# A change to a kernel

A Trainium2 kernel in raw Bass. Each change is traced through the code before it is run; then its result is given, and at the end why.

## The inputs

From the reference program:

~~~python
D_MODEL = 1024
BATCH = 1
SEQ = 1024
DEPTH = 2
DEC_BATCH = 8
DEC_SEQ = 1
PAST_LEN = 2048
PAGE_SIZE = 128
N_A = DEPTH // 2
N_B = DEPTH - N_A
GLA_HEADS = 4
GLA_DK = D_MODEL // 2 // GLA_HEADS
GLA_DV = (3 * D_MODEL // 4) // GLA_HEADS
GLA_QK = GLA_HEADS * GLA_DK
GLA_V = GLA_HEADS * GLA_DV
GLA_RANK = 16
GLA_TAU = 16.0
GLA_CHUNK = 64
HEAD_DIM = 64
DIL_KV_HEADS = 4
DIL_PAIRS = ((128, 1), (512, 4), (2048, 16))
N_GROUPS = len(DIL_PAIRS)
WIN_MAX = max(w for w, _ in DIL_PAIRS)
B_Q = N_GROUPS * DIL_KV_HEADS * HEAD_DIM
B_KV = DIL_KV_HEADS * HEAD_DIM
MEM_TOKENS = 256
MEM_HEADS = 4
MEM_Q = MEM_HEADS * HEAD_DIM
A_SPLITS = [GLA_QK, 2 * GLA_QK, 2 * GLA_QK + GLA_V, 2 * GLA_QK + 2 * GLA_V,
            2 * GLA_QK + 2 * GLA_V + GLA_RANK]
A_IN = 2 * GLA_QK + 2 * GLA_V + GLA_RANK + MEM_Q
A_OUT = GLA_V + MEM_Q
B_IN = B_Q + MEM_Q
B_OUT = B_KV + MEM_Q
D_FF = -(-8 * D_MODEL // (3 * 256)) * 256
ROPE_THETA = 10000.0
EPS = 1e-6
def setup_inputs(seed: int = 0) -> dict:
    key = jax.random.key(seed)
    ks = iter(jax.random.split(key, 32))
    def nrm(shape, scale):
        return jax.random.normal(next(ks), shape, jnp.float32) * scale
    def gain(shape):
        return 1.0 + nrm(shape, 0.05)
    win_rows = min(WIN_MAX, PAST_LEN)
    return {
        "x_prompt": nrm((BATCH, SEQ, D_MODEL), 1.0),
        "x_sample": nrm((DEC_BATCH, DEC_SEQ, D_MODEL), 1.0),
        "state_gla": nrm((N_A, DEC_BATCH, GLA_HEADS, GLA_DK, GLA_DV), 0.5),
        "cache_win_k": nrm((DEC_BATCH, win_rows, DIL_KV_HEADS, HEAD_DIM), 1.0),
        "cache_win_v": nrm((DEC_BATCH, win_rows, DIL_KV_HEADS, HEAD_DIM), 1.0),
        "cache_mem_k": nrm((DEPTH, DEC_BATCH, MEM_TOKENS, MEM_HEADS, HEAD_DIM), 1.0),
        "cache_mem_v": nrm((DEPTH, DEC_BATCH, MEM_TOKENS, MEM_HEADS, HEAD_DIM), 1.0),
        "mem_prompt": nrm((BATCH, MEM_TOKENS, D_MODEL), 1.0),
        "norm1": gain((DEPTH, D_MODEL)),
        "norm2": gain((DEPTH, D_MODEL)),
        "a_w_in": nrm((N_A, D_MODEL, A_IN), D_MODEL ** -0.5),
        "a_w_gate2": nrm((N_A, GLA_RANK, GLA_QK), GLA_RANK ** -0.5),
        "a_b_gate": nrm((N_A, GLA_QK), 0.1),
        "a_g_onorm": gain((N_A, GLA_DV)),
        "a_w_out": nrm((N_A, A_OUT, D_MODEL), A_OUT ** -0.5),
        "kv_norm": gain((D_MODEL,)),
        "w_kv": nrm((D_MODEL, 2 * B_KV), D_MODEL ** -0.5),
        "g_k": gain((HEAD_DIM,)),
        "b_w_in": nrm((N_B, D_MODEL, B_IN), D_MODEL ** -0.5),
        "b_g_q": gain((N_B, HEAD_DIM)),
        "b_w_out": nrm((N_B, B_OUT, D_MODEL), B_OUT ** -0.5),
        "mem_norm": gain((DEPTH, D_MODEL)),
        "w_mem_kv": nrm((DEPTH, D_MODEL, 2 * MEM_Q), D_MODEL ** -0.5),
        "g_mem_q": gain((DEPTH, HEAD_DIM)),
        "g_mem_k": gain((DEPTH, HEAD_DIM)),
        "w_ffn_gu": nrm((DEPTH, D_MODEL, 2 * D_FF), D_MODEL ** -0.5),
        "w_ffn_down": nrm((DEPTH, D_FF, D_MODEL), D_FF ** -0.5),
    }
def setup_inputs(seed=0):
    import zlib
    import numpy as np
    out = dict(_drawn_inputs(seed))
    spreads = {}
    factors = {'b_g_q': 8.0, 'g_mem_q': 8.0}
    for name, (base, spread) in spreads.items():
        noise = np.random.default_rng([zlib.crc32(name.encode()), seed]).standard_normal(out[name].shape)
        drawn = base * np.exp(spread * noise) if base else spread * noise
        out[name] = __import__('jax').numpy.asarray(drawn.astype(out[name].dtype))
    for name, factor in factors.items():
        out[name] = (out[name] * factor).astype(out[name].dtype)
    return out
~~~

## The kernel

This version passes the check below. Parts that the changes do not touch are left out, as marked.

~~~python
from contextlib import ExitStack
import numpy as np
import concourse.bass as bass
from concourse import mybir
F32 = mybir.dt.float32
F32R = mybir.dt.float32r
BF16 = mybir.dt.bfloat16
U8 = mybir.dt.uint8
ACT = mybir.ActivationFunctionType
ALU = mybir.AluOpType
AX = mybir.AxisListType
P = 128
D = 1024
KT = D // P
SEQ, NB = 1024, 8
T = SEQ + NB
CH = T // 3
NCH = 3
MEM = 256
HD = 64
H = 4
# ... lines 22 to 24 left out
JFF = FF // (2 * P)
# ... lines 26 to 31 left out
NA_IN = 23
B_M, B_K, B_Q, B_V = range(0, 2), range(2, 4), range(4, 10), range(10, 12)
NB_IN = 12
NB_NORM = 30
U_MEM = 0
U_AIN = U_MEM + 8
U_AOUT = U_AIN + NA_IN
U_FFA = U_AOUT + KT
U_KV = U_FFA + 6 * JFF
U_BOUT = U_KV + NB_IN
U_FFB = U_BOUT + 4
NUNIT = U_FFB + 6 * JFF
G_N1, G_N2, G_KV, G_MN = 0, 16, 32, 40
G_MQ, G_MK, G_Q, G_K, G_ON, G_BIAS = 56, 58, 60, 61, 62, 64
NG = 68
def chunk(c):
    return slice(c * CH, (c + 1) * CH)
# ... lines 49 to 51 left out
def tiles_by_chunk(t0):
    return [(t, c) for t in range(t0) for c in range(NCH)] + [(t, c) for c in range(NCH) for t in range(t0, KT)]
def last_added(order, c):
    return order.index((KT - 1 if c < NCH - 1 else KT - 2, c))
def added_before(order, m):
    return sum(1 for i in range(m) if order[i][0] > 0 and i < len(order) - 1 and i != last_added(order, order[i][1]))
# ... lines 58 to 70 left out
def turned_pieces(rows, g, c):
    lo, n = c * CH, min(CH, SEQ - c * CH)
    out = []
    if g == 1:
        for nb in range(2):
            a, b = max(lo, 512 * nb), min(lo + n, 512 * nb + 512)
            if a < b:
                into = rows[:, 512 * nb:512 * nb + 512].rearrange("p (r m) -> p r m", r=4)[:, :, (a - 512 * nb) // 4:(b - 512 * nb) // 4]
                out.append((into, lambda v, a=a, b=b: v[:, a - lo:b - lo].rearrange("p (m r) -> p r m", r=4)))
    else:
        into = rows[:, 0:SEQ].rearrange("p (c m) -> p c m", c=8)[:, :, lo // 8:(lo + n) // 8]
# ... lines 82 to 86 left out
    before = {0: blk - 1 if blk >= 1 else None, 1: blk - 4 if blk >= 4 else None, 2: None}[g]
# ... lines 88 to 94 left out
def trunk_program(nc, x_d, mem_d, w_d, cst_d, lvl_d, tri_d, gain_d, gate2_d, rope_d, state_d,
# ... lines 96 to 98 left out
    with ctx:
# ... lines 100 to 127 left out
        O_L = O_C + 18144
        sq = at("sq", [P, KT, CH], O_L)
# ... lines 130 to 217 left out
        banks = [bank(i) for i in range(8)]
# ... lines 219 to 223 left out
        s_whi, s_wlo, s_wused = sem("w_hi_made"), sem("w_split"), sem("w_used")
# ... lines 225 to 238 left out
        s_res = sem("residual_added")
        s_tsq, s_tacc = sem("tile_squares"), sem("tile_squares_added")
# ... lines 241 to 244 left out
        s_df, s_ex, s_mu, s_ss, s_cp, s_sz, s_kt, s_kv, s_st, s_go, s_oe = (sem("gla_" + n) for n in (
            "exponents", "decays", "decayed", "level_scores", "scores_kept", "scores_cleared", "keys_kept", "updates", "states", "outs", "outs_kept"))
        s_gst, s_sin, s_sout = sem("gla_state_written"), sem("sample_states_landed"), sem("sample_states_written")
        s_prep, s_sx, s_sxk, s_su, s_sn, s_so, s_sst, s_sy = (sem("sample_" + n) for n in (
            "operands_made", "operands_turned", "operands_kept", "updates", "states", "outs", "outs_normed", "outs_gated"))
        s_bs = sem("gla_block_sums")
        s_gland, s_gsmp, s_orm, s_osc, s_otp, s_y, s_chi, s_clo = (sem(n) for n in (
            "gate_landed", "sample_gates_landed", "out_rstds", "out_normed", "outs_turned", "outs_gated", "mix_hi", "mix_split"))
        s_rope, s_rsw, s_rc, s_rs_ = (sem("rope_" + n) for n in ("landed", "swapped", "cos", "sin_and_sum"))
        s_tri_in, s_tri, s_sel, s_ones3, s_kp, s_hsp = (sem(n) for n in (
            "masks_landed", "masks_cast", "head_rows_made", "ones_set", "window_keys_turned", "residual_spilled"))
        s_v3t, s_v3 = sem("window_values_turned"), sem("window_values_kept")
        s_w1, s_m1, s_mt, s_mr, s_nm = (sem("window_" + n) for n in ("scores", "max", "max_turned", "max_rows", "max_negated"))
        s_w2, s_we, s_wo, s_woc, s_wl, s_wor, s_wod = (sem("window_" + n) for n in (
            "key_scores", "exps", "outs", "outs_copied", "sums_copied", "sums_inverted", "outs_scaled"))
        s_wc, s_wpz, s_wqb, s_wkn, s_d1, s_db, s_de, s_dr, s_dp, s_dpn_, s_dpt_, s_dptk_, s_dn, s_dnb_, s_dvn, s_do, s_dok = (
            sem("step_window_" + n) for n in ("cache_landed", "probs_cleared", "queries", "new_keys", "scores", "bias", "exps", "sums_inverted",
                                              "probs", "new_probs", "probs_turned", "probs_kept", "new_apart", "new_spread", "new_values", "outs", "outs_kept"))
        s_h = sem("residual_landed")
        s_cache = sem("cache_landed")
        s_sc, s_mx, s_nb, s_pe, s_ra, s_pn, s_pt, s_ptk, s_po, s_pok = (sem("mem_" + n) for n in (
            "scores", "max", "bias", "exps", "sums_inverted", "probs", "probs_turned", "probs_kept", "outs", "outs_kept"))
        s_qz, s_qb, s_dsc, s_dnb, s_dpe, s_dra, s_dpn, s_dpt, s_dptk, s_dpo, s_dpok = (sem("step_mem_" + n) for n in (
            "cleared", "queries", "scores", "bias", "exps", "sums_inverted", "probs", "probs_turned", "probs_kept", "outs", "outs_kept"))
        NORM_A1, NORM_A2, NORM_KV, NORM_B2 = (1 + 3 * i for i in range(4))
        SQ_A1, SQ_KV = 1, 4
# ... lines 271 to 276 stand in the diff
            return max((m for m in range(n) if NORM_BANK[m] == NORM_BANK[n]), default=None)
        HN_MK, HN_MQA = 0, 4
        HEAD_A = ([(mk_raw[:, i // 2, i % 2], G_MK + i // 2, mk_t[:, i // 2, i % 2]) for i in range(4)]
                  + [(mq_a[:, i % 2, chunk(i // 2)], G_MQ, mq_a[:, i % 2, chunk(i // 2)]) for i in range(2 * NCH)])
        STEPS_A, STEPS_B, STEPS_AO = steps_of(NA_IN), steps_of(NB_IN), tiles_by_chunk(5)
        MEM_TURN = range(6, 10)
        STEPS_BO = [(0, 0), (1, 0), (2, 0), (0, 1), (1, 1), (0, 2), (1, 2)] + [(t, c) for c in range(NCH) for t in range(2 if c else 3, KT)]
        C1_END = 2 * CH
        def dest_b(t):
            if t in B_M:
                return mq_b[:, t - B_M[0]], G_MQ + 1
            if t in B_K:
                return k_b[:, t - B_K[0]], G_K
            if t in B_Q:
                return q_b[:, t - B_Q[0]], G_Q
            return v_b[:, t - B_V[0]], None
        STAGED = [(t, c) for t, c in STEPS_B if t in B_Q[2:]]
        def place_b(t, c):
            if (t, c) in STAGED:
                return stage[:, STAGED.index((t, c)) % NSTAGE]
            return dest_b(t)[0][:, chunk(c)]
        HEAD_B = [(place_b(t, c), dest_b(t)[1], c) for t, c in STEPS_B[:NB_NORM]]
        ROPE_B = [i for i, (t, c) in enumerate(STEPS_B[:NB_NORM]) if t not in B_M]
        ROPE_STAGED = [ROPE_B.index(STEPS_B.index(tc)) for tc in STAGED]
        HN_B = 10
        def rope_done(i):
# ... lines 303 to 307 left out
        MM_AIN = 0
        MM_AOUT = MM_AIN + 2 * NA_IN
        MM_FFA = MM_AOUT + 2 * KT
        MM_FF = 4 * 2 + 23
        MM_KV = MM_FFA + MM_FF * JFF
        MM_BOUT = MM_KV + 2 * NB_IN
        MM_FFB = MM_BOUT + 20
        EV_KV = 8 + 3 * NA_IN
        EV_END = EV_KV + 3 * NB_IN
# ... lines 317 to 339 left out
        def tile_ready(eng, mm0, u0, t, c):
            if c < NCH - 1:
                eng.wait_ge(s_mm, mm0 + (3 * c + t if t < 3 else 2 * t + c) + 1)
            else:
                eng.wait_ge(s_wused, u0 + t + 1)
        block = ctx.enter_context(nc.Block())
        @block.sync
        def _(sp):
# ... lines 348 to 367 left out
            load_groups(2, U_AOUT // WSLOT + 1)
            load_unit(U_AOUT + 2)
# ... lines 370 to 374 left out
            sp.wait_ge(s_wused, U_AIN + NA_IN)
# ... lines 376 to 407 left out
            for u in range(U_AOUT + 3, U_AOUT + 5):
                load_unit(u)
            load_groups((U_AOUT + 5) // WSLOT, NUNIT // WSLOT)
# ... lines 411 to 414 left out
        def _(pool):
            def split(s, landed, made, used):
                pool.wait_ge(s_w[s], landed)
                if used is not None:
                    pool.wait_ge(s_wused, used)
                nc.gpsimd.tensor_tensor(w_hi[:, s], w_raw[:, s], zero[:].broadcast_to([P, 1024]), ALU.add).then_inc(s_whi, 1)
# ... lines 421 to 430 left out
            G_GLA = (U_AOUT - 1) // WSLOT
# ... lines 432 to 435 left out
            split_unit(U_AOUT - 1)
# ... lines 437 to 448 left out
            pool.wait_ge(s_wused, U_AIN + NA_IN)
# ... lines 450 to 474 left out
            split_unit(U_AOUT)
# ... lines 476 to 479 left out
            split_unit(U_AOUT + 1)
            with pool.Fori((U_AOUT + 2) // WSLOT, U_KV // WSLOT) as g:
                for s in range(WSLOT):
                    split(s, 16 * g + 16, WSLOT * g + (s + 1), WSLOT * g + (s + 1 - WSLOT))
            def scaled(t):
                u = U_KV + t
# ... lines 486 to 492 left out
            for t in range(NB_IN):
                u = U_KV + t
# ... lines 495 to 498 left out
            pool.wait_ge(s_wused, U_KV + NB_IN)
# ... lines 500 to 508 left out
            with pool.Fori((U_KV + NB_IN) // WSLOT, NUNIT // WSLOT) as g:
# ... lines 510 to 514 left out
        def _(pe):
            def product(out, parts, middle=None, between=None):
                n = len(parts)
                for i, (wh, wl, xh, xl) in enumerate(parts):
                    if middle and i == n // 2:
                        pe.wait_ge(*middle)
                    if between and i == n // 2 + 1:
                        between()
                    pe.matmul(out, wh, xh, start=(i == 0), stop=False)
                    pe.matmul(out, wh, xl, start=False, stop=False)
                    mm = pe.matmul(out, wl, xh, start=False, stop=(i == n - 1))
                return mm
# ... lines 527 to 530 left out
            def norm_sum(n, nk, width):
# ... lines 532 to 534 left out
                if n in (NORM_A2 + 2, NORM_B2 + 2):
                    pe.wait_ge(s_tsq, 24 if n < NORM_B2 else 48)
                for k in range(nk):
                    src = sq[:, k, 0:width] if n < NORM_A2 or NORM_KV <= n < NORM_B2 else sq[:, ((n - 1) % NCH, SQ_LAST)[k], 0:width]
# ... lines 539 to 545 left out
            def mem_tile(t):
# ... lines 547 to 555 left out
                li, c0 = t // 4, T - 2 * MEM
                mm = product(banks[t % 6][:, 0:MEM], tile_parts((U_MEM + t) % WSLOT, slice(c0 + li * MEM, c0 + (li + 1) * MEM)), middle)
                mm.then_inc(s_wused, 1)
            pe.wait_ge(s_cst, 16)
            for k in range(KT):
                if k % HK == 0:
                    pe.wait_ge(s_sq, k // HK + 1)
                mm = pe.matmul(norm_bank(0, MEM), ones, sq[:, k, 0:MEM], start=(k == 0), stop=(k == KT - 1))
# ... lines 564 to 602 left out
            def step_product(u0, ev0, norm, n, t, c, between=None):
# ... lines 604 to 610 left out
                mm = product(banks[n % 3][:, 0:CH], tile_parts((u0 + t) % WSLOT, chunk(c)), middle, between)
                mm.then_inc(s_mm if c < NCH - 1 else s_wused, 1)
# ... lines 613 to 787 left out
                                sample_outs(hh - 2)
                            state_updates(hh - 1)
                        if l in (2, 3):
                            outs(hh - 1, l - 2)
                        if l in (5, 6):
                            outs_turned(hh - 1, l - 5)
                        if l == 7:
                            sample_updates(hh - 1)
            sample_outs(H - 2)
            state_updates(H - 1)
            sample_updates(H - 1)
            for half in range(2):
                outs(H - 1, half)
            sample_outs(H - 1)
            outs_turned(H - 1, 0)
            outs_turned(H - 1, 1)
            pe.wait_ge(s_sst, 4 * H)
            for hh in range(H):
                half = slice(HD * (hh % 2), HD * (hh % 2) + HD)
                c0 = (hh // 2) * P
                pe.transpose(banks[1][:, hh * P:(hh + 1) * P], v_one[:, hh * DV:hh * DV + P], ident)
                mm = pe.matmul(banks[2][half, c0:c0 + P], v_one[:, hh * DV + P:(hh + 1) * DV], ident, start=True, stop=True)
            mm.then_inc(s_sx, 1)
            def tiles_product(order, u0, ready, free_sem, free0, nk=KT, per_unit=1, between=None, first_chunk=None):
                for n, (t, c) in enumerate(order):
                    u = u0 + t // per_unit
# ... lines 814 to 825 stand in the diff
                        between(n)
            def after_outs(c):
                if c == 1:
                    pe.wait_ge(s_sy, 1)
                    pe.wait_ge(s_y, 2 * H)
                pe.wait_ge(s_clo, c + 2)
            def sums_between(sums):
                def between(n):
                    if n in sums:
                        norm_sum(sums[n], 1, CH)
                return between
            tiles_product(STEPS_AO, U_AOUT, after_outs, s_res, 0, between=sums_between({19: NORM_A2, 22: NORM_A2 + 1}))
            def swiglu(L, norm, u0, next_norm):
                def step(j, first=False, last=False):
                    def at_(base, k):
                        return base if first else k * j + base
                    def gate_up(q, c):
                        s = (u0 + q) % WSLOT
                        if c == 0 or first:
# ... lines 845 to 851 stand in the diff
                            pe.wait_ge((s_sil, s_hid)[q % 2], at_(6 * JFF * L + c + 1, 6))
                        elif not first:
                            pe.wait_ge(s_down, at_(24 * JFF * L - 6 + 3 * q + c + 1, 24))
                        mm = product(banks[3 * (q % 2) + c][:, 0:CH], tile_parts(s, chunk(c)), middle)
                        mm.then_inc(s_mm if c < NCH - 1 else s_wused, 1)
                    def down(c, late=False):
                        sd = [(u0 + 4) % WSLOT, (u0 + 5) % WSLOT]
                        pe.wait_ge(s_hlo, at_(6 * JFF * L + 3 + c + 1, 6))
                        for m in range(KT):
                            n = KT * c + m
                            if late and n == 5:
                                pe.wait_ge(s_hid, at_(6 * JFF * L + 2 + 1, 6))
                            elif n < 6:
                                pe.wait_ge(s_sil if n < 3 else s_hid, at_(6 * JFF * L + 3 + n % 3 + 1, 6))
                            else:
                                pe.wait_ge(s_down, at_(24 * JFF * L + n - 5, 24))
                            if late and n == 11:
                                pe.wait_ge(s_hid, at_(6 * JFF * L + 3 + 2 + 1, 6))
                            cols = slice(m * P, (m + 1) * P)
                            mm = product(banks[n % 6][:, 0:CH], [(w_hi[:, sd[f], cols], w_lo[:, sd[f], cols], hid_hi[:, f, chunk(c)],
                                                                  hid_lo[:, f, chunk(c)]) for f in range(2)])
                            if n < 23:
                                mm.then_inc(s_mm, 1)
                            else:
                                mm.then_inc(s_wused, 2)
                            if late and n == KT + 4:
# ... lines 878 to 901 left out
            swiglu(0, NORM_A2, U_FFA, NORM_KV)
            for n, (t, c) in enumerate(STEPS_B):
# ... lines 904 to 907 left out
                step_product(U_KV, EV_KV, NORM_KV, n, t, c)
# ... lines 909 to 996 left out
            def values_turned(i):
# ... lines 998 to 1000 left out
                for m in range(2):
                    for t in range(2):
                        c0 = (2 * m + t) * P
                        mm = pe.transpose(banks[4 + i % 2][:, c0:c0 + P], tokens_of(v_b[:, t], g, 2 * b + m), ident)
# ... lines 1005 to 1097 left out
            tiles_product(STEPS_BO, U_BOUT, after_mix, s_res, 24, nk=4, per_unit=2,
                          between=sums_between({14: NORM_B2, 21: NORM_B2 + 1}), first_chunk=mix0)
            swiglu(1, NORM_B2, U_FFB, None)
        @block.scalar
        def _(act):
# ... lines 1103 to 1110 left out
            def square_half(n, src, half, width):
# ... lines 1112 to 1114 left out
                nc.scalar.activation(sq[:, k, 0:width], src[:, k], ACT.Square).then_inc(s_sq, 1)
# ... lines 1116 to 1118 left out
            def unit_hi(u):
                act.wait_ge(s_w[u % WSLOT], 16 * (u // WSLOT + 1))
                if u >= WSLOT:
                    act.wait_ge(s_wused, u + 1 - WSLOT)
# ... lines 1123 to 1133 left out
            def head_square(i, src):
                if i >= 2:
                    act.wait_ge(s_hsum, i - 1)
                nc.scalar.activation(hsq[:, i % 2, 0:src.shape[1]], src, ACT.Square).then_inc(s_hsq, 1)
# ... lines 1138 to 1152 left out
            for t in range(8):
                li, j = t // 4, t % 4
                dst = mk_raw[:, li, j] if j < 2 else mv_raw[:, li, j - 2]
                act.wait_ge(s_wused, U_MEM + t + 1)
# ... lines 1157 to 1280 left out
            act.wait_ge(s_wused, U_AIN + NA_IN)
# ... lines 1282 to 1290 left out
            def outs_normed(hh, half):
# ... lines 1292 to 1298 left out
                for b in range(4):
                    op = nc.scalar.activation(o_toks[hh // 3][:, 4 * half + b], out(b), ACT.Square, accum_out=ss[:, b:b + 1])
# ... lines 1301 to 1309 left out
            def sample_kept(r):
                out = banks[0 if r == H - 1 else 7][:, 0:DV]
                act.wait_ge(s_so, r + 1)
                nc.scalar.activation(o_junk[:], out, ACT.Square, accum_out=o_st[:, 0, r:r + 1]).then_inc(s_sst, 1)
# ... lines 1314 to 1382 left out
            prompt = slice(0, SEQ)
            act.wait_ge(s_ss, NSTEP * H)
            act.wait_ge(s_y, 2 * (H - 1))
            mix_hi(slice(0, 3), prompt, o_a[:, 0:3, prompt]).then_inc(s_chi, 1)
            mix_hi(slice(4, 5), prompt, o_a[:, 4:5, prompt]).then_inc(s_chi, 1)
            act.wait_ge(s_sout, 48)
            mix_hi(slice(6, 8), slice(0, T), mq_a[:]).then_inc(s_chi, 1)
            act.wait_ge(s_st, NBLK * H)
            act.dma_start(gstate_d[H - 1], st[:, NBLK - 1]).then_inc(s_gst, 16)
            for half in range(2):
                outs_normed(H - 1, half)
            sample_kept(H - 1)
            for c in range(NCH):
                cols = slice(c * CH, min((c + 1) * CH, SEQ))
                act.wait_ge(s_y, 2 * (H - 1) + (1 if c == 0 else 2))
                op = mix_hi(slice(3, 6, 2), cols, o_a[:, 3:6:2, cols])
                if c == NCH - 1:
                    act.wait_ge(s_sy, 1)
                    op = mix_hi(slice(0, 6), slice(SEQ, T), o_a[:, :, SEQ:T])
                op.then_inc(s_chi, 1)
            act.wait_ge(s_cp, NBLK * H)
            act.wait_ge(s_sn, 8 * H)
            act.wait_ge(s_gst, 16 * H)
            act.dma_start(h[:, 2:KT], x_d[:, 2:KT]).then_inc(s_h, 16)
            act.wait_ge(s_clo, A_CLO)
            act.dma_start(h[:, 0:2], x_d[:, 0:2]).then_inc(s_h, 16)
# ... lines 1409 to 1421 stand in the diff
                        else:
                            norm_hi(norm + c, x_hi[:, :, chunk(c)])
            residual_squares(0, STEPS_AO, NORM_A2, {19: [("rstd", 0)], 20: [("hi", 0)], 22: [("rstd", 1), ("hi", 1)], 23: [("rstd", 2), ("hi", 2)]})
            def swiglu(L, u0, mm0, late):
                def step(j, first=False, last=False):
                    def at_(base, k):
                        return base if first else k * j + base
                    for f in range(2):
                        for c in range(NCH):
                            if c < NCH - 1:
                                act.wait_ge(s_mm, at_(mm0 + (2 * c + 1 if first and f == 0 else 4 * f + c + 1), MM_FF))
                            else:
                                act.wait_ge(s_wused, at_(u0 + 2 * f + 1, 6))
                            done = 6 * JFF * L + 3 * f + c - 2
                            if done > 0 or not first:
                                act.wait_ge(s_hid, at_(done, 6))
                            nc.scalar.activation(sil[:, c], banks[c][:, 0:CH], ACT.Silu).then_inc(s_sil, 1)
                        if last and f == 1:
                            nc.scalar.preload_act_table_set("natural_log_exp_and_others")
                        for c in range(NCH):
                            if last and f == 1 and c == NCH - 1:
                                norm_square(0)
                            act.wait_ge(s_hid, at_(6 * JFF * L + 3 * f + c + 1, 6))
                            nc.scalar.activation(hid_hi[:, f, chunk(c)], hid[:, c], ACT.Copy).then_inc(s_hhi, 1)
                step(0, first=True)
                with act.Fori(1, JFF - 1 if late else JFF) as j:
# ... lines 1448 to 1450 left out
            def norm_square(c, halves_=range(2)):
                for half in halves_:
# ... lines 1453 to 1455 left out
                    nc.scalar.activation(sq[:, k], h[:, k, chunk(c)], ACT.Square).then_inc(s_sq, 1)
# ... lines 1457 to 1462 left out
            def kept(n):
                t, c = STEPS_B[n]
                tile_ready(act, MM_KV, U_KV, t, c)
# ... lines 1466 to 1481 left out
            for n in range(3 * NB_IN):
# ... lines 1483 to 1507 left out
            act.wait_ge(s_wused, U_KV + NB_IN)
# ... lines 1509 to 1560 left out
            residual_squares(1, STEPS_BO, NORM_B2, {14: [("rstd", 0)], 17: [("hi", 0)], 22: [("rstd", 1), ("hi", 1)], 23: [("rstd", 2), ("hi", 2)]})
# ... lines 1562 to 1568 left out
        def _(dve):
            def fold(i, n, width):
                v = sq[:, :, 0:width]
                dve.wait_ge(s_sq, 2 * i + 2)
                nc.vector.tensor_tensor(v[:, 0:4], v[:, 0:4], v[:, 4:8], ALU.add).then_inc(s_f1, 1)
                dve.wait_ge(s_f1, i)
                nc.vector.tensor_tensor(v[:, 0:2], v[:, 0:2], v[:, 2:4], ALU.add).then_inc(s_fold, 1)
            def half_fold(i):
                dve.wait_ge(s_sq, 2 * i + 2)
                nc.vector.tensor_tensor(sq[:, 0:HK], sq[:, 0:HK], sq[:, HK:KT], ALU.add).then_inc(s_fold, 1)
# ... lines 1579 to 1652 left out
            def cumulate(hh, blocks=range(NBLK)):
                z = gate_bufs[hh][0]
                dve.wait_ge(s_la, hh + 1)
                for b in blocks:
                    cols = slice(b * P, (b + 1) * P)
                    nc.vector.tensor_tensor_scan(b_cums[hh % 2][:, cols], ones, z[:, cols], 0.0, ALU.mult, ALU.add).then_inc(s_bc, 1)
# ... lines 1659 to 1754 left out
            def states(hh, half):
                for b in range(4 * half, 4 * half + 4):
# ... lines 1757 to 1766 left out
                    else:
                        dve.wait_ge(s_st, NBLK * hh + b)
                        nc.vector.scalar_tensor_tensor(out=st[:, b], in0=st[:, b - 1], scalar=b_end[:, b:b + 1], in1=up,
                                                       op0=ALU.mult, op1=ALU.add).then_inc(s_st, 1)
            def sample_states(r):
# ... lines 1772 to 1774 left out
                for b in range(NB):
                    bk = banks[b % 4 if r == H - 1 else 4 + b % 4]
                    nc.vector.scalar_tensor_tensor(out=st_ring[r % 2][:, b], in0=st_ring[r % 2][:, b], scalar=a_smp[:, r, b:b + 1],
                                                   in1=bk[:, (b // 4) * DV:(b // 4 + 1) * DV], op0=ALU.mult, op1=ALU.add).then_inc(s_sn, 1)
# ... lines 1779 to 1791 left out
            dve.wait_ge(s_wused, U_AIN + NA_IN)
# ... lines 1793 to 1833 left out
                    outs_gated(H - 1, c)
                if c == 0:
                    dve.wait_ge(s_gst, 16 * H)
                if c == 1:
                    dve.wait_ge(s_sx, SX_OUTS)
                    dve.wait_ge(s_gsmp, 16)
                    for rows, bk, g0 in ((slice(0, 4), banks[1], G_ON), (slice(4, 6), banks[2], G_ON + 1)):
                        n = rows.stop - rows.start
                        for j in range(4):
                            op = nc.vector.scalar_tensor_tensor(out=o_a[:, rows, SEQ + j:T:4],
                                                                in0=bk[:, 0:n * P].rearrange("p (n m) -> p n m", n=n)[:, :, 32 * j:32 * j + 2],
                                                                scalar=gain[:, g0:g0 + 1], in1=g_smp[:, rows, j::4], op0=ALU.mult, op1=ALU.mult)
                    op.then_inc(s_sy, 1)
                dve.wait_ge(s_chi, NCH + c + 1)
                mix_lo(slice(3, 6), cols, o_a[:, 3:6, cols])
                if c == NCH - 1:
                    mix_lo(slice(0, 6), slice(SEQ, T), o_a[:, :, SEQ:T])
                mix_lo(slice(6, 8), chunk(c), mq_a[:, :, chunk(c)]).then_inc(s_clo, 1)
            def add_residual(L, order, mm0, u0, per_unit, norm, g0, between):
                n_added = added_before(order, 3 * KT)
                mm = 0
                def square_added(m):
                    t, c = order[m]
                    if t == 0 or m == 3 * KT - 1:
                        return
                    acc = sq[:, c]
# ... lines 1860 to 1866 stand in the diff
                    if c < NCH - 1 or t % per_unit < per_unit - 1:
                        mm += 1
# ... lines 1869 to 1875 stand in the diff
                        if part == "apply":
                            apply_chunk(norm + c, c, g0)
                        else:
                            lo_chunk(norm + c, c)
# ... lines 1880 to 1886 stand in the diff
                        return base if first else k * j + base
                    def hidden(f, c):
                        i = 6 * JFF * L + 3 * f + c
                        dve.wait_ge(s_sil, at_(i + 1, 6))
                        if c < NCH - 1:
                            dve.wait_ge(s_mm, at_(mm0 + (2 * c + 2 if first and f == 0 else 4 * f + 2 + c + 1), MM_FF))
                        else:
                            dve.wait_ge(s_wused, at_(u0 + 2 * f + 2, 6))
                        if i >= 3 or not first:
                            dve.wait_ge(s_hlo, at_(i - 2, 6))
                        nc.vector.tensor_tensor(hid[:, c], sil[:, c], banks[3 + c][:, 0:CH], ALU.mult).then_inc(s_hid, 1)
                    def hidden_lo(f, c):
                        dve.wait_ge(s_hhi, at_(6 * JFF * L + 3 * f + c + 1, 6))
                        nc.vector.tensor_tensor(hid_lo[:, f, chunk(c)], hid[:, c], hid_hi[:, f, chunk(c)].bitcast(F32), ALU.subtract).then_inc(s_hlo, 1)
                    def down_added(n):
                        c, m = divmod(n, KT)
                        if n < 23:
                            dve.wait_ge(s_mm, at_(mm0 + 8 + n + 1, MM_FF))
                        else:
                            dve.wait_ge(s_wused, at_(u0 + 6, 6))
                        i = 24 * JFF * L + n
                        if not first:
                            dve.wait_ge(s_down, at_(i - 23, 24))
                        nc.vector.tensor_tensor(h[:, m, chunk(c)], h[:, m, chunk(c)], banks[n % 6][:, 0:CH], ALU.add).then_inc(s_down, 1)
                    late = last and last_norm is not None
                    for f in range(2):
# ... lines 1913 to 1958 left out
            for n in range(3 * NB_IN):
# ... lines 1960 to 1974 left out
                if n - 1 in ROPE_B:
# ... lines 1976 to 1982 left out
                    nc.vector.tensor_tensor(x, x, turned, ALU.add).then_inc(s_rs_, 1)
                    dve.wait_ge(s_hrs, HN_B + n)
                    dve.wait_ge(s_rs_, 2 * i + 2)
                    if i in ROPE_STAGED:
                        t = STAGED[ROPE_STAGED.index(i)][0]
                        for into, of in turned_pieces(q_b[:, t - B_Q[0]], (t - B_Q[0]) // 2, c):
                            op = nc.vector.tensor_tensor(into, of(x), of(root), ALU.mult)
                        op.then_inc(s_hn, 1)
                    else:
                        nc.vector.tensor_tensor(x, x, root, ALU.mult).then_inc(s_hn, 1)
                elif 1 <= n <= NB_NORM:
                    x, g, c = HEAD_B[n - 1]
                    head_apply(HN_B + n - 1, x, g, x)
                mem_attention(1, mq_b, n)
                if n in SMP_DVE:
                    if n == SMP_DVE[0]:
                        dve.wait_ge(s_hn, HN_B + 8)
                    mem_samples(1, mq_b, SMP_DVE.index(n))
                if n == NB_NORM + 3:
                    dve.wait_ge(s_hn, rope_done(-1))
                    nc.vector.memset(qw_blk[:], 0.0).then_inc(s_wqb, 1)
                    dve.wait_ge(s_wqb, 1)
                    for g in range(3):
                        for t2 in range(2):
                            for par in range(2):
                                v = qw_blk[halves_of[par], g, t2]
                                diag = bass.AP(v.tensor, v.offset + 2 * t2 + par, [[3 * 2 * NB * 32, HD], [36, NB]])
# ... lines 2010 to 2017 stand in the diff
                for b in range(NBLK // per):
                    for hh in (2 * pair, 2 * pair + 1):
                        dve.wait_ge(s_w1, i + 1)
                        nc.vector.tensor_reduce(m_col[:, g, hh, per * b:per * (b + 1)], banks[i % 4][:].rearrange("p (n m) -> p n m", n=per),
                                                AX.X, ALU.max).then_inc(s_m1, 1)
                        i += 1
                return i
            def window_samples(part):
                if part == 0:
                    dve.wait_ge(s_d1, 1)
                    nc.vector.tensor_reduce(wst[:, 0:1], banks[6][:, 0:3 * NWIN], AX.X, ALU.max, negate=True).then_inc(s_db, 1)
                    dve.wait_ge(s_db, 1)
                    nc.vector.tensor_scalar(wst[:, 1:2], wst[:, 0:1], HD ** -0.5, None, ALU.mult).then_inc(s_db, 1)
                if part == 1:
                    dve.wait_ge(s_de, 1)
                    nc.vector.reciprocal(wst[:, 3:4], wst[:, 2:3]).then_inc(s_dr, 1)
                    dve.wait_ge(s_dr, 1)
                    nc.vector.tensor_scalar(pd[:], pd[:], wst[:, 3:4], None, ALU.mult).then_inc(s_dp, 1)
                    dve.wait_ge(s_dp, 1)
                    nc.vector.tensor_reduce(wst[:, 4:5], pd[:, :, P], AX.X, ALU.add).then_inc(s_dpn_, 1)
                    dve.wait_ge(s_dpn_, 1)
                    nc.vector.tensor_scalar(wst[:, 8:16], smp_col, wst[:, 4:5], None, ALU.mult).then_inc(s_dn, 1)
                if part == 2:
                    dve.wait_ge(s_dnb_, 1)
                    nc.vector.tensor_tensor(v_new[:], banks[6][:, 384:384 + 2 * NB].rearrange("p (t b) -> p t b", t=2), v_b[:, :, SEQ:T],
                                            ALU.mult).then_inc(s_dvn, 1)
                if part == 3:
                    dve.wait_ge(s_do, 1)
                    nc.vector.tensor_tensor(w_own[:], banks[6][:, 0:256], smp_head.rearrange("p t m -> p (t m)"), ALU.mult).then_inc(s_dp, 1)
                    dve.wait_ge(s_dvn, 1)
                    dve.wait_ge(s_do, 2)
                    nc.vector.tensor_tensor(tok_b[:, :, SEQ:T], banks[6][:, 256:256 + 2 * NB].rearrange("p (t b) -> p t b", t=2), v_new[:],
                                            ALU.add).then_inc(s_dok, 1)
# ... lines 2051 to 2056 stand in the diff
                        nc.vector.tensor_copy(wk[:, :, g2, :, P], k_b[:, :, SEQ:T]).then_inc(s_wkn, 1)
                if x == 3:
                    mem_samples(1, mq_b, 4)
                if x == 4:
                    window_samples(0)
            window_samples(1)
            for g in range(3):
                for b in range(2):
                    n = 2 * g + b
                    dve.wait_ge(s_mt, n + 1)
                    src = banks[n % 4][0:H, :]
                    if g == 0:
                        nc.vector.tensor_copy(m_row[:, 512 * b:512 * b + 512], src).then_inc(s_mr, 1)
                        continue
                    if n == 4:
                        window_samples(2)
                    dve.wait_ge(s_mr, n if g == 1 else 4 + b)
                    src = src.rearrange("p (n m) -> p n m", n=4)
                    nc.vector.tensor_tensor(tokens_of4(m_row[:], g, b), tokens_of4(m_row[:], g, b), src, ALU.max).then_inc(s_mr, 1)
            dve.wait_ge(s_mr, 6)
            nc.vector.tensor_scalar(nm_row[:], m_row[:], -1.0, None, ALU.mult).then_inc(s_nm, 1)
            window_samples(3)
            def mix_lo_tok(c, n):
                dve.wait_ge(s_chi, A_CHI + n)
                nc.vector.tensor_tensor(x_lo[:, 0:2, chunk(c)], tok_b[:, :, chunk(c)], x_hi[:, 0:2, chunk(c)].bitcast(F32), ALU.subtract).then_inc(s_clo, 1)
            def mix_lo_mem(c, n):
# ... lines 2083 to 2092 left out
                dve.wait_ge(s_wl, 2 * n + 2)
                nc.vector.reciprocal(o_rl[:, cols], o_rl[:, cols]).then_inc(s_wor, 1)
                dve.wait_ge(s_wor, n + 1)
                dve.wait_ge(s_woc, 2 * n + 2)
                nc.vector.tensor_tensor(tok_b[:, pair, cols], o_sb[:, cols], o_rl[:, cols], ALU.mult).then_inc(s_wod, 1)
            def last_scaled(part, cols):
                nc.vector.reciprocal(o_rl[:, cols], o_rl[:, cols]).then_inc(s_wor, 1)
                dve.wait_ge(s_wor, 4 + part)
                for x in range(2):
                    op = nc.vector.tensor_tensor(tok_b[halves_of[x], 1, cols], banks[5 + 2 * x][halves_of[x], cols.start - 512:cols.stop - 512],
                                                 o_rl[halves_of[x], cols], ALU.mult)
                op.then_inc(s_wod, 1)
            for pair, b in ((0, 0), (0, 1), (1, 0)):
                scaled(pair, b)
            dve.wait_ge(s_dok, 1)
            dve.wait_ge(s_chi, A_CHI + 1)
            nc.vector.tensor_tensor(mix_lo0[:, 0:2], tok_b[:, :, chunk(0)], mix_hi0[:, 0:2].bitcast(F32), ALU.subtract).then_inc(s_clo, 1)
            dve.wait_ge(s_chi, A_CHI + 2)
            nc.vector.tensor_tensor(mix_lo0[:, 2:3], mq_b[:, 0:1, chunk(0)], mix_hi0[:, 2:3].bitcast(F32), ALU.subtract)
            nc.vector.tensor_tensor(mix_lo0[:, 3:4], mq_b[:, 1:2, chunk(0)], mix_hi3[:].bitcast(F32), ALU.subtract).then_inc(s_clo, 1)
            dve.wait_ge(s_wo, 2 * NW)
            mix_lo_mem(1, 3)
            dve.wait_ge(s_wl, 8)
            last_scaled(0, slice(512, C1_END))
            mix_lo_tok(1, 5)
            last_scaled(1, slice(C1_END, SEQ))
# ... lines 2119 to 2125 stand in the diff
_E_ORDER = np.concatenate([np.arange(hh * DV, hh * DV + P) for hh in range(H)]
                          + [np.arange(hh * DV + P, (hh + 1) * DV) for hh in range(H)])
def _constants():
    i = np.arange(P)
    half = i // 64
    ident = np.eye(P)
    head = (half[:, None] == half[None, :]) * 1.0
    swap = (i[:, None] == (i[None, :] ^ 32)) * 1.0
    own = (i[:, None] % 32 // H == np.arange(NB)[None, :]) & (i[:, None] // 32 == np.arange(NB)[None, :] // 2)
    smp = own * 1.0
    smp_head = (i[:, None, None] % H == 2 * np.arange(2)[None, :, None] + half[None, None, :]).reshape(P, 2 * P) * 1.0
    cst = np.concatenate([ident, np.ones((P, P)), head, swap, smp, smp_head], axis=1).astype(np.float32)
    lvl = []
    for s in (1, 2, 4, 8, 16, 32, 64):
        same = (i[:, None] // (2 * s)) == (i[None, :] // (2 * s))
        lvl.append(same & (i[:, None] % (2 * s) < s) & (i[None, :] % (2 * s) >= s))
    lvl.append(np.eye(P, dtype=bool))
    lvl = np.stack(lvl, 1).astype(np.uint8)
    ge = i[None, :] >= i[:, None]
    no = -1e30
    turn = i[:, None] % 2 == i[None, :] % 2
    tri = np.stack([ident, np.where(ge, 0, no), np.where(ge.T, 0, no),
                    np.where(ge & turn, 0, no), np.where(ge.T & turn, 0, no)], 1).astype(np.float32)
    pos = np.concatenate([np.arange(SEQ), np.full(NB, 2048)]).astype(np.float32)
    half_n = HD // 2
# ... lines 2151 to 2160 left out
def _ffn_units(gu, down):
    g, u = _tiles(gu[:, :FF]), _tiles(gu[:, FF:])
    d = down.reshape(FF // P, P, D)
    order = [x for j in range(JFF) for x in (g[2 * j], u[2 * j], g[2 * j + 1], u[2 * j + 1], d[2 * j], d[2 * j + 1])]
    return np.stack(order)
# ... lines 2166 to 2220 left out
~~~

## The check

Each version is built for the chip and then run in the instruction-level simulator with its race detector on. The run must end, and the outputs must be finite and agree with the reference within bounds. A version can fail by a data race, a semaphore race, a deadlock, NaN or inf, wrong values, a read of memory that it has not written, or a refusal by the build. The simulator fills memory that was never written with NaN and refuses most reads of bytes that still belong to an earlier tile.

## Change 1, to the kernel above

~~~diff
--- before.py
+++ after.py
@@ -271,6 +271,9 @@
         W_BY_ACT = 11
         SQ_LAST = 3 + (3 * KT - 1) % 5
         NORM_BANK = (6, 7, 4, 5, 6, 7, 6, 7, 3, 5, 6, 7, 6)
+        def OUT_BANK(n):
+            return (n + 1) % 5
+        sq_bank = banks[5][:, 0:CH]
         def norm_bank(n, width):
             return banks[NORM_BANK[n]][:, 0:width]
         def norm_before(n):
@@ -814,12 +817,12 @@
                     pe.wait_ge(s_wlo, u + 1)
                     if t == 0:
                         ready(c)
-                    if n >= 6:
-                        pe.wait_ge(free_sem, free0 + n - 5)
+                    if n >= 5:
+                        pe.wait_ge(free_sem, free0 + n - 4)
                     parts = tile_parts(u % WSLOT, chunk(c), nk, (t % per_unit) * nk * P)
                     if first_chunk and c == 0:
                         parts = [(wh, wl, *first_chunk[k]) for k, (wh, wl, _, _) in enumerate(parts)]
-                    mm = product(banks[n % 6][:, 0:CH], parts)
+                    mm = product(banks[OUT_BANK(n)][:, 0:CH], parts)
                     last = c == NCH - 1 and t % per_unit == per_unit - 1
                     mm.then_inc(s_wused if last else s_mm, 1)
                     if between:
@@ -845,7 +848,8 @@
                             pe.wait_ge(s_wlo, at_(u0 + q + 1, 6))
                         middle = None
                         if first and q < 2:
-                            pe.wait_ge(s_res, 24 * L + 18 + 3 * q + c + 1)
+                            if 3 * q + c < 5:
+                                pe.wait_ge(s_res, 24 * L + 20 + 3 * q + c)
                             pe.wait_ge(s_lo, norm_half(norm + c, 0))
                             middle = s_lo, norm_half(norm + c, 1)
                         if q >= 2:
@@ -1409,13 +1413,16 @@
             def residual_squares(L, order, norm, between):
                 for n, (t, c) in enumerate(order):
                     act.wait_ge(s_res, 24 * L + n + 1)
-                    if n >= 5 and order[n - 5][0] > 0:
-                        t0, c0 = order[n - 5]
-                        if n - 5 == last_added(order, c0):
+                    in_bank = t > 0 and n < 3 * KT - 1
+                    added = [m for m in range(n) if order[m][0] > 0]
+                    if in_bank and added:
+                        c0 = order[added[-1]][1]
+                        if added[-1] == last_added(order, c0):
                             act.wait_ge(s_fold, norm + c0)
                         else:
-                            act.wait_ge(s_tacc, added_before(order, 3 * KT) * L + added_before(order, n - 4))
-                    nc.scalar.activation(sq[:, c] if t == 0 else sq[:, 3 + n % 5], h[:, t, chunk(c)], ACT.Square).then_inc(s_tsq, 1)
+                            act.wait_ge(s_tacc, added_before(order, 3 * KT) * L + added_before(order, added[-1] + 1))
+                    out = sq[:, c] if t == 0 else sq_bank if in_bank else sq[:, SQ_LAST]
+                    nc.scalar.activation(out, h[:, t, chunk(c)], ACT.Square).then_inc(s_tsq, 1)
                     for part, c in between.get(n, []):
                         if part == "rstd":
                             norm_rstd(norm + c, CH)
@@ -1860,7 +1867,7 @@
                     dve.wait_ge(s_tsq, 24 * L + m + 1)
                     if t > 1:
                         dve.wait_ge(s_tacc, n_added * L + added_before(order, order.index((t - 1, c)) + 1))
-                    op = nc.vector.tensor_tensor(acc, acc, sq[:, 3 + m % 5], ALU.add)
+                    op = nc.vector.tensor_tensor(acc, acc, sq_bank, ALU.add)
                     op.then_inc(s_fold if m == last_added(order, c) else s_tacc, 1)
                 for n in range(3 * KT):
                     t, c = order[n]
@@ -1869,7 +1876,7 @@
                         dve.wait_ge(s_mm, mm0 + mm)
                     else:
                         dve.wait_ge(s_wused, u0 + t // per_unit + 1)
-                    nc.vector.tensor_tensor(h[:, t, chunk(c)], h[:, t, chunk(c)], banks[n % 6][:, 0:CH], ALU.add).then_inc(s_res, 1)
+                    nc.vector.tensor_tensor(h[:, t, chunk(c)], h[:, t, chunk(c)], banks[OUT_BANK(n)][:, 0:CH], ALU.add).then_inc(s_res, 1)
                     if n >= 1:
                         square_added(n - 1)
                     for part, c in between.get(n, []):
@@ -1880,7 +1887,7 @@
                 apply_chunk(norm + 2, 2, g0)
                 lo_chunk(norm + 2, 2)
             dve.wait_ge(s_h, 32)
-            add_residual(0, STEPS_AO, MM_AOUT, U_AOUT, 1, NORM_A2, G_N2, {19: [("apply", 0)], 21: [("lo", 0)], 22: [("apply", 1), ("lo", 1)]})
+            add_residual(0, STEPS_AO, MM_AOUT, U_AOUT, 1, NORM_A2, G_N2, {19: [("apply", 0)], 21: [("lo", 0)], 22: [("apply", 1)], 23: [("lo", 1)]})
             def swiglu(L, u0, mm0, last_norm):
                 def step(j, first=False, last=False):
                     def at_(base, k):
@@ -2010,8 +2017,8 @@
                                 nc.vector.tensor_copy(diag, q_b[halves_of[par], 2 * g + t2, SEQ:T]).then_inc(s_wqb, 1)
             dve.wait_ge(s_tri_in, 16)
             nc.vector.tensor_copy(tri[:], tri_raw[:]).then_inc(s_tri, 1)
-            for hh in range(H):
-                dve.wait_ge(s_wused, U_KV + NB_IN)
+            dve.wait_ge(s_wused, U_KV + NB_IN)
+            def head_row(hh):
                 nc.vector.tensor_copy(sel[:, hh], ident[0:H, hh:hh + 1].broadcast_to([H, P])).then_inc(s_sel, 1)
             def maxima(i, pair, g):
                 per = 4 if g == 2 else 2
@@ -2051,6 +2058,8 @@
             i = 0
             for x, (pair, g) in enumerate(MAX_ORDER):
                 i = maxima(i, pair, g)
+                if x != 1 and x <= H:
+                    head_row(max(x - 1, 0))
                 if x == 1:
                     mem_samples(1, mq_b, 3)
                     for g2 in range(3):
@@ -2119,7 +2128,7 @@
             mix_lo_mem(2, 4)
             mix_lo_tok(2, 6)
             dve.wait_ge(s_h, 48)
-            add_residual(1, STEPS_BO, MM_BOUT, U_BOUT, 2, NORM_B2, G_N2 + KT, {14: [("apply", 0)], 18: [("lo", 0)], 22: [("apply", 1), ("lo", 1)]})
+            add_residual(1, STEPS_BO, MM_BOUT, U_BOUT, 2, NORM_B2, G_N2 + KT, {14: [("apply", 0)], 18: [("lo", 0)], 22: [("apply", 1)], 23: [("lo", 1)]})
             swiglu(1, U_FFB, MM_FFB, None)
 _OUTS = [("y", (P, KT, T)), ("gstate", (H, P, DV)), ("sstate", (H, P, NB, DV)), ("kwin", (P, 2, T)), ("vwin", (P, 2, T)),
          ("mk", (P, 2, 2, MEM)), ("mv", (P, 2, 2, MEM))]
~~~

### Trace

1. The hunks, in the diff's order.
 - 271: adds `OUT_BANK(n) = (n + 1) % 5` and `sq_bank = banks[5][:, 0:CH]` (344 fp32, 1376 bytes, inside a 2 KiB bank).
 - 814: `tiles_product` moves from `banks[n % 6]` to `banks[OUT_BANK(n)]`; the free wait starts at n = 5 with `free0 + n - 4`.
 - 845: `swiglu` first-trip gate/up waits on `s_res` become `24 * L + 20 + 3 * q + c` for the first five products.
 - 1409: ScalarE squares go to PSUM bank 5 instead of a ring of five `sq` slots, with new waits on `s_fold` and `s_tacc`.
 - 1860, 1869: VectorE reads `sq_bank` and `banks[OUT_BANK(n)]`.
 - 1880, 2119: `("lo", 1)` moves from step 22 to step 23 in both layers.
 - 2010, 2051: the four `sel` copies move into the loop of maxima, as `head_row`.

2. Bank rotation. Outputs at n = 0, 1, 2, 3, 4, 5 take banks 1, 2, 3, 4, 0, 1; n = 12 takes 3; n = 23 takes 4. Reuse is at distance 5. n = 5 waits `free0 + 1`, the residual add of n = 0; n = 12 waits `free0 + 8`, the add of n = 7; n = 23 waits `free0 + 19`, the add of n = 18. Each is the previous holder of that bank, so reuse inside the loop is closed by `pe.wait_ge(free_sem, free0 + n - 4)`.

3. Handover to `swiglu`. Gate/up product i = 3q + c writes bank i. The last holders of banks 0 to 4 are n = 19, 20, 21, 22, 23, and the wait `24 * L + 20 + i` is exactly the add of n = 19 + i. Bank 5 (i = 5) has no `s_res` wait. Its last read is the square add of m = 22, which VectorE issues before its final `lo_chunk(norm + 2, 2)`; PE waits `s_lo` for chunk 2 before that product. Closed by `pe.wait_ge(s_lo, norm_half(norm + c, 0))`.

4. The single square slot. STEPS_AO is t = 0..4 over three chunks (n = 0..14), then (5..7, 0) at 15–17, (5..7, 1) at 18–20, (5..7, 2) at 21–23. The first square in bank 5 is n = 3, with nothing before it. At n = 4, `added[-1]` = 3 and the wait is `s_tacc` 1, the add of m = 3, which VectorE issues in its step 4 after `s_res` 5. At n = 18, `added[-1]` = 17 is `last_added(order, 0)`, so the wait is `s_fold` 4. At n = 22 it is m = 21, counted in `s_tacc`. n = 23 goes to `SQ_LAST` in SBUF. In STEPS_BO, n = 3 and n = 5 have t = 0 and skip the bank; n = 4 looks back to m = 2 and n = 6 to m = 4, both correct. Each order holds 17 `s_tacc` additions, so the layer offset matches. Slot reuse closes on those waits.

5. Legality: ScalarE writes fp32 into PSUM, and the VectorE add takes one PSUM input and one SBUF input. The Trainium skill's PSUM page allows both (4-byte writes, at most one PSUM tensor input). Banks 0 to 4 are the product's and bank 5 the squares', so PE does not collide with them; norm sums at n = 4, 5, 6 and 10, 11, 12 use banks 6, 7, 6.

6. Does the `lo` move lock anything? ScalarE step 22 does the square, `rstd` 1 and `hi` 1. VectorE step 22 adds m = 21, then applies chunk 1; step 23 adds residual 23, adds m = 22 (its square was issued in ScalarE step 22), then `lo` 1 after `hi` 1. ScalarE's square 23 waits `s_res` 24, which VectorE gives before `lo` 1. No cycle appears.

7. `head_row`: x = 0 gives 0, x = 2 gives 1, x = 3 gives 2, x = 4 gives 3, so all four rows and four `s_sel` increments remain. The consumer of `sel` is left out. The one wait on `s_wused` stays ahead of the first copy on the same queue.

8. What did the start of each output product inherit? The rotation now starts at bank 1, so what held bank 1 before STEPS_AO? PE ends GLA with `pe.transpose(banks[1][:, hh * P:(hh + 1) * P], ...)` for four heads, filling bank 1, and matmuls into `banks[2]`, then `s_sx`. The reader is VectorE inside `if c == 1`: `in0=bk[...]` with `bk` being `banks[1]` then `banks[2]`, ending in `op.then_inc(s_sy, 1)`. So bank 1 is live until `s_sy` reaches 1.

9. Which wait holds product n = 0? It is (0, 0). Its waits are `pe.wait_ge(s_wlo, u + 1)` and `ready(0)`, which is `after_outs(0)`. In that function `pe.wait_ge(s_sy, 1)` stands under `if c == 1`, so for c = 0 only `pe.wait_ge(s_clo, 2)` runs. n < 5, so no `free_sem` wait applies.

10. What does `s_clo` ≥ 2 prove? The loop on VectorE increments `s_clo` once per chunk, three in all. `after_outs(2)` needs 4, and the passing kernel runs, so at least one increment precedes the loop. Then 2 is reached no later than chunk 0's closing `mix_lo(slice(6, 8), ...).then_inc(s_clo, 1)`. The bank 1 reads come after it, in chunk 1, and also wait on `s_sx` and `s_gsmp`. Nothing in `s_clo` 2 covers them.

11. Could `s_wlo` cover them? It follows the Pool's `split_unit(U_AOUT)`; the lines before that are partly left out. The printed splitter waits on weight landings and `s_wused`, and no printed Pool wait names `s_sy`. In the old rotation n = 0 went to bank 0, and n = 1, 2 went to banks 1, 2 only after `after_outs(1)` had waited `s_sy`. The sample columns 1024..1031 belong to chunk 2, so the wait at c == 1 guarded exactly the banks. Shifting the rotation by one puts bank 1 in front of that guard.

12. Consequence: the `start=True` matmul of n = 0 writes bank 1, columns 0..343, on all partitions while VectorE may still have its reads (columns up to 511) ahead of it. No semaphore orders the pair. The PSUM page says to guard by bank and quadrant, and that a PE write beside a VectorE read there is a collision. If PE gets there first, the sample outputs are also finite garbage, but the unordered access is met first.

13. Remaining places. n = 1 into bank 2 follows `s_sy`. Bank 5's first square in layer 0 follows `s_res` 4, behind PE's and VectorE's earlier work. In layer 1, `last_scaled` reads banks 5 and 7 on VectorE before `add_residual`, and the first square waits `s_res` 26. Which banks the window's last products hold when STEPS_BO begins at bank 1 rests partly on left-out lines.

14. Weighing: the square slot, the rotation and the `swiglu` handover all close. The one fault is product (0, 0) of STEPS_AO writing bank 1 before VectorE's chunk-1 reads of the turned sample outputs, with `s_sy` waited one product too late. The forecast is a data race on PSUM bank 1.

Verdict before the run: it fails with a data race (chance of passing: 6 in 100).

### Result

The version failed with a data race.

~~~text
PsumBankConflict: PSUM bank conflict (core 0): PE WRITE(bank1) and the earlier DVE READ(bank1) both use PSUM bank 1, partitions 0-31, and nothing orders them: the earlier instruction is DVE instruction #405 and engine PE is only synchronized with DVE instructions through #402.
Prior Instruction I-12574 : DVE TensorScalarPtr wait:S[sample_gates_landed]>=16 out=[dt.float32@o_a_71_set+1024:[[6192, 128], [1032, 4], [4, 2]]] in=[dt.float32@bank1_set:[[512, 128], [128, 4], [1, 2]], dt.float32@gain_56_set+62:[[68, 128], [1, 1]], dt.float32@g_smp_136_set:[[48, 128], [4, 8]]] op0=AluOpType.mult reverse0=False op1=AluOpType.mult reverse1=False apply_transpose=False is_tensor_scalar_addr=False is_scalar_tensor_tensor=True is_tensor_tensor_scan=False negate_second_output=False 
Current Instruction I-3709 :  PE Matmult wait:S[mix_split]>=2 out=[dt.float32@bank1_set:[[512, 128], [1, 344]]] in=[dt.float32r@x_hi_52_set:[[8256, 128], [1, 344]], dt.float32r@w_hi_50_set+1024:[[3072, 128], [1, 128]]] start_tensor_calc=True stop_tensor_calc=False tile_size=(128, 128) tile_position=(0, 0) 
~~~

## Trying a fix

Steps 8 to 12 found this: I-12574, VectorE #405, reads bank 1, while I-3709, `mix_split` ≥ 2, starts product 0 there with VectorE ordered only through #402. The repair must put `s_sy` before product 0; moving the existing guard to chunk 0 keeps the new rotation.

~~~diff
--- before.py
+++ after.py
@@ -829,5 +829,5 @@
                         between(n)
             def after_outs(c):
-                if c == 1:
+                if c == 0:
                     pe.wait_ge(s_sy, 1)
                     pe.wait_ge(s_y, 2 * H)
~~~

PE now waits `s_sy` 1 and `s_y` 2 * H before product 0, and queue order carries both to every later product. VectorE reaches them using the PE transposes already issued and ScalarE splits, none of which needs an output product, so no cycle appears. The main risk is a second fault hidden by the first: STEPS_BO also starts at bank 1, and its `after_mix` and the window's last banks are left out. That leaves moderate confidence. Chance of passing: 73 in 100.

The patched version passed the check.

The run confirms that the moved guard closes the race and hides no second fault that the check finds; the patched version was not run on a chip. It cures the fault: `s_sy` is now waited before product 0. It gives up the overlap of product 0 with VectorE's chunk-1 reads. The try's "must put `s_sy` before product 0" is too strong: it could hold only while product 0 writes bank 1, and even there another wait that covers VectorE's chunk-1 reads would serve. `OUT_BANK` is another place to mend, if product 0 kept bank 0 and the `swiglu` handover counts were renumbered.

## Why change 1 failed

The deciding rule is the Trainium skill's PSUM page: a PE write and a VectorE read on one bank and quadrant must be ordered, because where the two overlap in time the result is PSUM_COLLISION and mostly wrong reads. Before the change `n % 6` gave product 0 bank 0, and products 1 and 2 got banks 1 and 2 after the `s_sy` wait. A chip would be exposed to harm when the two accesses overlap, and also when product 0 lands first, since VectorE would then read its sums in columns 0 to 343 in place of the turned sample outputs (not run).

The trace in hindsight. Steps 8 to 11 decided it, and they hold. Step 12 is off on one number: "columns up to 511". The reads are `[:, :, 32 * j:32 * j + 2]` with j to 3 over four blocks of 128, so the last column is 384 + 97 = 481; the conclusion stands. Step 3 leaned on VectorE issue order and the left-out `norm_half`, step 7 on the unseen consumer of `sel`, and steps 11 and 13 on left-out lines. The patched version keeps the rotation, the handover counts, the square bank, the moved `lo` and `head_row`, and it passed, so for the check those doubts close, the start of `STEPS_BO` at bank 1 included. No run tested any of these hunks alone.

To carry over. When a change renumbers a PSUM bank rotation, check for each of the first products what the bank holds from the phase before, and whether the wait protecting that reader comes before that product or only before a later one.
